# A change to a kernel

A Trainium2 kernel in raw Bass. Each change is traced through the code before it is run; then its result is given, and at the end why.

## The inputs

From the reference program:

~~~python
D_MODEL = 1024
BATCH = 1
SEQ = 512
DEPTH = 2
HEAD_DIM = 64
N_MEM = 256
MEM_HEADS = 4
MEM_WIDTH = MEM_HEADS * HEAD_DIM
RWKV_HEADS = 12
RWKV_WIDTH = RWKV_HEADS * HEAD_DIM
DECAY_LORA = 64
AAA_LORA = 64
GATE_LORA = 128
SHIFT_WIDTH = 3 * RWKV_WIDTH + DECAY_LORA + AAA_LORA + GATE_LORA
A_IN_WIDTH = SHIFT_WIDTH + MEM_WIDTH
A_OUT_WIDTH = RWKV_WIDTH + MEM_WIDTH
DIL_GROUPS = ((128, 1), (512, 4), (2048, 16))
DIL_HEADS_PER_GROUP = 4
DIL_HEADS = DIL_HEADS_PER_GROUP * len(DIL_GROUPS)
DIL_WIDTH = DIL_HEADS * HEAD_DIM
DIL_BLOCK = 128
B_IN_WIDTH = DIL_WIDTH + MEM_WIDTH
B_OUT_WIDTH = DIL_HEADS_PER_GROUP * HEAD_DIM + MEM_WIDTH
D_FF = 2816
CONV_WIDTH = 3
ROPE_THETA = 10000.0
RMS_EPS = 1e-6
LNX_EPS = 64e-5
NEG_INF = -1e30
N_A = DEPTH // 2
N_B = DEPTH - N_A
kernel_name = "yoco_rwkv7_dilated_memory_convffn"
~~~

The reference program's inputs, by name, type and shape:

~~~text
x: float32 [1, 512, 1024]
mem: float32 [1, 256, 1024]
attn_norm: float32 [2, 1024]
a_w_in: float32 [1, 1024, 2816]
a_mu: float32 [1, 2560]
a_w0: float32 [1, 768]
a_w2: float32 [1, 64, 768]
a_a0: float32 [1, 768]
a_a2: float32 [1, 64, 768]
a_g2: float32 [1, 128, 768]
a_k_k: float32 [1, 768]
a_k_a: float32 [1, 768]
a_r_k: float32 [1, 12, 64]
a_lnx_w: float32 [1, 768]
a_lnx_b: float32 [1, 768]
a_w_out: float32 [1, 1024, 1024]
kv_norm: float32 [1024]
kv_w: float32 [1024, 1536]
kv_k_norm: float32 [64]
b_w_in: float32 [1, 1024, 1024]
b_q_norm: float32 [1, 64]
b_w_out: float32 [1, 512, 1024]
mem_norm: float32 [2, 1024]
mem_w_kv: float32 [2, 1024, 512]
mem_q_norm: float32 [2, 64]
mem_k_norm: float32 [2, 64]
ffn_norm: float32 [2, 1024]
ffn_w_up: float32 [2, 1024, 5632]
ffn_conv_w: float32 [2, 3, 5632]
ffn_conv_b: float32 [2, 5632]
ffn_w_down: float32 [2, 2816, 1024]
~~~

## The kernel

This version passes the check below. Parts that the changes do not touch are left out, as marked.

~~~python
from contextlib import ExitStack
import numpy as np
import concourse.bass as bass
from concourse import mybir
F32 = mybir.dt.float32
F32R = mybir.dt.float32r
ALU = mybir.AluOpType
ACT = mybir.ActivationFunctionType
AX = mybir.AxisListType
P = 128
HP = P // 2
T = 512
D = 1024
KD = D // P
# ... lines 15 to 22 left out
LEVELS = 5
FF = 2816
FT = FF // P
RES = 4
# ... lines 27 to 38 left out
N_SPLIT = N_OUTA + SLOTS
# ... lines 40 to 79 left out
def trunk(nc, xT, memT, consts, params, ropes, masks, w_small, w_mem, w_pairs, w_ring, outT):
    ctx = ExitStack()
    with ctx:
# ... lines 83 to 85 left out
        def sem(name):
            if name not in made:
                made[name] = ctx.enter_context(nc.semaphore(name))
            return made[name]
# ... lines 90 to 127 left out
        with ExitStack() as dilated_layer:
# ... lines 129 to 139 left out
            with ExitStack() as outputs:
                out_b_mem_hi = tensor(outputs, "out_b_mem_hi", [P, 2, T], F32R)
            b_raw = tensor(dilated_layer, "b_raw", [P, 2, T])
            with ExitStack() as outputs:
                out_b_dil_hi = tensor(outputs, "out_b_dil_hi", [P, 2, T], F32R)
                out_b_dil_lo = tensor(outputs, "out_b_dil_lo", [P, 2, T], F32R)
# ... lines 146 to 149 left out
            with ExitStack() as outputs:
                out_b_mem_lo = tensor(outputs, "out_b_mem_lo", [P, 2, T], F32R)
# ... lines 152 to 402 left out
        def _(pe):
            def mm(out, lhsT, rhs, first=True, last=True):
                return nc.tensor.matmul(out, lhsT, rhs, start=first, stop=last, skip_group_check=True)
# ... lines 406 to 423 left out
            def quarter(out, j, g, first, last):
# ... lines 425 to 427 left out
                for b in range(2):
# ... lines 429 to 433 left out
                    q = mm(out, q_lo[:, w, ks], h_hi[:, k, :], False, last and b == 1)
# ... lines 435 to 549 left out
            def inverse_y(j, v, post):
                pe.wait_ge(sem("ct"), LEVELS * j + (v + 1 - LEVELS))
                if v == 0:
                    pe.wait_ge(sem("x_one"), j)
                    if post:
                        pe.wait_ge(sem("yc"), j - 1)
                    if j < PAIRS:
                        pe.wait_ge(sem("w_sig"), j + 1)
                else:
                    pe.wait_ge(sem("dx_add"), LEVELS * j + (v - LEVELS))
                for hh in range(2):
                    for c in range(CP):
                        for p in range(2):
                            at = (hh * CP + c) * CHUNK
                            q = mm(bank[Y_BANKS[hh]][head(p), at:at + CHUNK], CT[head(p), v * 2 + hh, c, :], X[head(p), hh, c, :])
                    q.then_inc(sem("cx_mm"), 1)
# ... lines 566 to 671 left out
            def step(j, front, back, post, fill):
                if front:
# ... lines 674 to 687 left out
                for v in range(LEVELS):
                    if back:
                        inverse_y(j, v, post)
                        inverse_d(j, v)
                    fill(2 + 2 * v)
                    if v == 2 and front:
# ... lines 694 to 711 left out
                if front:
                    gram(j, 0)
                if back:
                    if front:
# ... lines 716 to 721 left out
                for c in range(1, NCH):
                    if back and c < NCH - 1:
                        chain(j, c)
                    if front and c == 1:
# ... lines 726 to 730 left out
                    if front and c == 2:
                        to_tokens(j, 1, lambda c: vx[:, c * P:(c + 1) * P], "shifted", 3 * j + 5, "d2", 2 * j + 2)
                    if front and c == 3:
                        gram(j, 1)
                    if front and c == 4:
                        to_tokens(j, 0, pieces(Bf), "bf", j + 1, "tok_sb", 3 * j + 1)
                    if front and c == 5:
                        to_tokens(j, 1, pieces(AR[:, 0, :, :]), "ar", 2 * j + 2, "tok_sb", 3 * j + 2)
                    if not front:
# ... lines 740 to 785 left out
            def out_slices(m, ks, last):
                n = N_OUTA + m
                split_ready(n)
                for i, k in enumerate(ks):
# ... lines 790 to 795 left out
                    q = mm(o, w_lo[:, n % 2, cs], out_high[k], False, last and i == len(ks) - 1)
# ... lines 797 to 850 left out
                for r in range(RES):
                    for m in (0, KD - 1):
                        q = mm(bank[7][:, 2 * r:2 * r + 2], residues(y[:, m, :])[:, r, :], ones[:, 0:2], m == 0, m > 0)
                q.then_inc(sem("x_ss"), 1)
            def scale_to_features(u):
                pe.wait_ge(sem("hn_wide"), u - U_Q + 1)
                if u >= U_Q + 2:
                    pe.wait_ge(sem("hn_done"), u - 1)
                for r in range(RES):
                    q = nc.tensor.transpose(bank[6 + u % 2][:, r * P:(r + 1) * P], residues(tok_wide(u))[:, r, :], ident)
                q.then_inc(sem("hn_tr"), 1)
            def values_to_tokens(i):
                pe.wait_ge(sem("v_raw"), i + 1)
                if i == 0:
                    pe.wait_ge(sem("hn_done"), U_END - 1)
                else:
                    pe.wait_ge(sem("v_ev"), i)
                for r in range(RES):
                    q = nc.tensor.transpose(bank[6][:, r * P:(r + 1) * P], residues(b_raw[:, i % 2, :])[:, r, :], ident)
                q.then_inc(sem("v_mm2"), 1)
            def scores(n):
                r, i, _ = step_of(n)
                rs = slice(r * P, (r + 1) * P)
                if n:
                    pe.wait_ge(sem("da_sm"), 2 * n)
                else:
                    pe.wait_ge(sem("ma_exp"), 4 * 2 * RES)
                    pe.wait_ge(sem("ma_pt"), 2 * 2 * RES)
                for q in range(3):
                    for b in range(2):
                        keys = kT[head(b), 2 * q + i, :] if q == 0 else kT[head(b), 2 * q + i, rs]
                        o = bank[2 * b][:, :] if q == 0 else bank[2 * b + 1][:, (q - 1) * P:q * P]
                        m = mm(o, qT[head(b), 2 * q + i, rs], keys)
                        if q == 2:
                            m.then_inc(sem(f"da_sc{b}"), 1)
            for s in range(20):
                def behind(k):
                    if k == 2 and s == 1:
                        token_sums()
                    if k == 2 and 2 <= s - 2 < QK_TILES:
                        scale_to_features(unit(s - 2))
                    if k == 3 and 0 <= s - 1 < QK_TILES:
                        head_sums(unit(s - 1))
                    v = s - QK_TILES
                    if k == 1 and 0 <= v < RES:
                        mem_scores(1, v)
                    if k == 2 and 2 <= v:
                        mem_outputs(1, v - 2)
                    if k == 3 and v >= 1:
# ... lines 900 to 907 stand in the diff
                    pe.wait_ge(sem("v_raw"), s - 1 - QK_TILES)
                elif 2 <= s < QK_TILES:
                    pe.wait_ge(sem("hn_sqd"), unit(s - 2) + 1)
                b = s % 2 if s < QK_TILES else 4 + s % 2
                q = split_product(bank[b][:, :], n, b_hi, b_lo, KD, between=behind,
# ... lines 913 to 918 stand in the diff
                pe.wait_ge(sem("da_pn"), 2 * n + 2)
# ... lines 920 to 928 stand in the diff
                                                sm[n % 3][:, b, q * P:(q + 1) * P], ident)
                    if (b, qs[0]) != (0, 4):
                        m.then_inc(sem("da_tr"), 1)
            def outputs(n):
                r, i, p = step_of(n)
                pe.wait_ge(sem("da_pt"), 2 * n + 2)
                pe.wait_ge(sem("da_ptv"), n + 1)
                if n:
                    pe.wait_ge(sem("da_y"), n)
                else:
                    pe.wait_ge(sem("ma_y"), 2 * RES)
                for q in range(6):
                    for b in range(2):
                        s = 2 * i + b + (4 * (q - 3) if q >= RES else 0)
                        at = weight_block(b, q)
                        m = mm(bank[7][head(b), 0:P], vtok[:, q if q < RES else r, s * HD:(s + 1) * HD],
                               pT[:, p, at:at + P], q == 0, q == 5)
                        if q == 5:
                            m.then_inc(sem("da_o"), 1)
            def out_b_slice(m, i):
                n, b, k = N_OUTB + m // 2, m % 2, OUT_B_ORDER[i]
                ks = slice((4 * b + k) * P, (4 * b + k + 1) * P)
                high, low = out_b_operand(k)
                o = bank[out_bank(3, m)][:, :]
                mm(o, w_hi[:, n % 2, ks], high, i == 0, False)
                mm(o, w_hi[:, n % 2, ks], low, False, False)
                return mm(o, w_lo[:, n % 2, ks], high, False, i == 3)
            def out_b_memory(m):
                split_ready(N_OUTB + m // 2)
                for i in range(2):
# ... lines 959 to 976 stand in the diff
                for i in range(2 if m < 4 else 0, 4):
                    if m == 0:
                        pe.wait_ge(sem("y_split"), KD + i + 1)
                    q = out_b_slice(m, i)
                q.then_inc(used if m % 2 else sem("out_half"), 1)
            mlp(1, 5 * KD)
        @block.scalar
        def _(act):
            def root(out, in_, count, eps):
                return nc.scalar.activation(out, in_, ACT.Sqrt, bias=eps, scale=1.0 / count)
            def copy(out, in_):
                return nc.scalar.activation(out, in_, ACT.Copy)
            act.wait_ge(sem("tables_in"), 32)
            act.wait_ge(sem("derived"), 3)
            nc.scalar.activation(derived[:, PAIRS * NPAR:PAIRS * NPAR + 2], par[:, MU_WA:MU_WA + 2], ACT.Identity,
                                 scale=-1.0, bias=ones[:, 0:1]).then_inc(sem("derived"), 1)
            def input_high(k):
                act.wait_ge(sem("x_in" if k < 4 else "x_rest_in"), 16)
                nc.scalar.activation(h_hi[:, k, :], y[:, k, :], ACT.Identity, scale=col(G_ATTN0 + k)).then_inc(sem("in_hi"), 1)
            def weights_high(g):
                if g % 4 == 0:
                    act.wait_ge(landed[g // 4], 16)
                o = g - QSLOTS
                if o >= 0 and o % 4 == 3:
                    act.wait_ge(used, o // 4 + 1)
                elif o >= 0:
                    act.wait_ge(sem("q_used"), 3 * (o // 4) + o % 4 + 1)
                copy(q_hi[:, g % QSLOTS, :], ring[:, g // 4, (g % 4) * QW:(g % 4 + 1) * QW]).then_inc(sem("q_high"), 1)
            def query_out(i):
                act.wait_ge(used, N_QM0 + i + 1)
                nc.scalar.activation(qm_a[:, i, :], bank[i][:, :], ACT.Identity, scale=col(G_MQ0))
                nc.scalar.activation(qm_sq[:, i, :], bank[i][:, :], ACT.Square).then_inc(sem("hn_sqd"), 1)
            for g in range(4):
                input_high(2 * g)
                weights_high(g)
                input_high(2 * g + 1)
            for g in range(4, 8):
                weights_high(g)
                for k in range(2 * g - 8, 2 * g - 6):
                    nc.scalar.activation(x_sq[k], y[:, k, :], ACT.Square).then_inc(sem("xsq"), 1)
            query_out(0)
            act.wait_ge(sem("mem_in"), 32)
            for k in range(KD):
                if k % 4 == 0:
                    weights_high(8 + k // 4)
                nc.scalar.activation(memh[0][:, k, :], memx[:, k, :], ACT.Square).then_inc(sem("msq"), 1)
            query_out(1)
            for g in range(10, 15):
                weights_high(g)
# ... lines 1026 to 1091 left out
                    act.wait_ge(sem("ma_o"), g)
                for t in range(2):
                    act.wait_ge(sem("ma_tr"), 2 * g + t + 1)
                    copy(mem_turned[l][:, t, :, :], bank[b + t][:, :].rearrange("p (h u) -> p h u", u=P)).then_inc(sem("ma_pt"), 1)
            def mem_output(l, c):
                g = RES * l + c
                act.wait_ge(sem("ma_o"), g + 1)
                for i in range(2):
                    q = copy(mem_result(l, i, c), bank[mem_banks[l][2]][:, i * P:(i + 1) * P])
                q.then_inc(sem("ma_y"), 1)
            for i in range(2):
                mem_exps(0, i)
                memory_value(1, i)
            def bchunks(a):
                return a.rearrange("p (c t) -> p c t", t=CHUNK)
            def inverse_y(j, v):
                for hh in range(2):
                    act.wait_ge(sem("cx_mm"), 2 * (LEVELS * j + (v + 1 - LEVELS)) + hh - 1)
                    copy(flat(Y1[:, hh, :, :]), bank[Y_BANKS[hh]][:, hh * CP * CHUNK:(hh + 1) * CP * CHUNK]).then_inc(sem("y1_sb"), 1)
            def state(j, c):
                if c == 1:
                    act.wait_ge(sem("n_mm"), j)
                    act.wait_ge(sem("fs"), j)
                else:
                    act.wait_ge(sem("st_mm"), (NCH - 2) * j + (c + 1 - NCH))
                b = (c - 1) % 2
                nc.scalar.activation(S[:, c, :], bank[6 + b][:, (c - 1) // 2 * HD:((c - 1) // 2 + 1) * HD], ACT.Identity,
                                     scale=fS[:, c - 1:c]).then_inc(sem("s_up"), 1)
            def own_part(dst, b, j, k, sig):
                nc.scalar.activation(dst, bank[b][:, :], ACT.Identity, scale=dcol(j, k)).then_inc(sem(sig), 1)
            def step(j, front, back, post):
                if front:
                    act.wait_ge(sem("lora_mm"), 2 * j + 1)
                    if back:
                        act.wait_ge(sem("cc"), j)
                    nc.scalar.activation(lw[:, :, 1:], bchunks(bank[0][:, :]), ACT.Sigmoid, bias=pcol(j, PW0))\
                        .then_inc(sem("w_sig"), 1)
                    act.wait_ge(sem("lora_mm"), 2 * j + 2)
                    if back:
                        act.wait_ge(sem("bb"), j)
                    nc.scalar.activation(aa, bank[1][:, :], ACT.Sigmoid, bias=pcol(j, PA0)).then_inc(sem("a_sig"), 1)
                    if not back:
                        mem_turned_out(0, 0)
                        mem_exps(0, 2)
                if post:
                    act.wait_ge(sem("yc"), j - 1)
                    nc.scalar.activation(flat2(ysq), flat2(yc), ACT.Square).then_inc(sem("y_sq"), 1)
                if front:
                    act.wait_ge(sem("a_sig"), j + 1)
# ... lines 1141 to 1146 stand in the diff
                        act.wait_ge(sem("bf"), j)
                        act.wait_ge(sem("fs"), j)
# ... lines 1149 to 1155 stand in the diff
                    act.wait_ge(sem("y_sum"), 2 * j - 2)
                    root(ysd, ysd, HD, lnx_eps).then_inc(sem("y_sd"), 1)
                if front:
                    act.wait_ge(sem("krv_mm"), 3 * j + 1)
                    if back:
                        act.wait_ge(sem("rk"), j)
                    own_part(kx, KRV_BANKS[0], j, MUK, "own")
                    if not back:
                        mem_output(0, 0)
                        mem_turned_out(0, 1)
                        mem_exps(0, 3)
                if back:
                    inverse_y(j, 1)
                if front:
                    act.wait_ge(sem("shifted"), 3 * j + 3)
                    nc.scalar.activation(kkr, kx, ACT.Identity, scale=pcol(j, KKP)).then_inc(sem("kkr"), 1)
                    act.wait_ge(sem("kkr"), j + 1)
                    if back:
                        act.wait_ge(sem("kkss_mm"), j)
                    nc.scalar.activation(sc1, kkr, ACT.Square).then_inc(sem("kk_sq"), 1)
                    if not back:
                        mem_output(0, 1)
                        mem_turned_out(0, 2)
                if back:
                    inverse_y(j, 2)
                if post:
                    act.wait_ge(sem("yt_mm"), j - 1)
                    nc.scalar.activation(yln, bank[6][:, :], ACT.Identity, scale=pcol(j - 2, LNW), bias=pcol(j - 2, LNB))\
                        .then_inc(sem("y_ln"), 1)
                if back:
                    act.wait_ge(sem("g_mm"), j)
                    if post:
                        act.wait_ge(sem("y_out"), j - 1)
                    copy(gate, bank[6][:, :]).then_inc(sem("g_sb"), 1)
                if front:
                    act.wait_ge(sem("krv_mm"), 3 * j + 2)
                    own_part(rx, KRV_BANKS[1], j, MUR, "own")
                    if not back:
                        mem_output(0, 2)
                        mem_turned_out(0, 3)
                if back:
                    inverse_y(j, 3)
                    inverse_y(j, 4)
                if front:
                    act.wait_ge(sem("krv_mm"), 3 * j + 3)
                    if back:
                        act.wait_ge(sem("bonus"), j)
                    own_part(vx, KRV_BANKS[2], j, MUV, "own")
                    if not back:
# ... lines 1205 to 1210 left out
                    state(j, 2)
                if front:
                    act.wait_ge(sem("tok_mm"), 4 * j + 1)
                    copy(flat(Ktok), bank[0][:, :]).then_inc(sem("tok_sb"), 1)
                if back and not front:
                    split(N_SPLIT)
                if back:
                    state(j, 3)
                if back and not front:
                    split(N_SPLIT + 1)
                if front:
                    act.wait_ge(sem("tok_mm"), 4 * j + 2)
                    copy(flat(Vtok), bank[1][:, :]).then_inc(sem("tok_sb"), 1)
                if back:
                    state(j, 4)
                    state(j, 5)
                    state(j, 6)
                if front:
                    act.wait_ge(sem("tok_mm"), 4 * j + 4)
                    copy(WA[:, :, :, 1, :], bank[1][:, :].rearrange("p (c h d) -> p h c d", h=2, d=HD)).then_inc(sem("tok_sb"), 1)
                if back:
                    state(j, 7)
            def split(n):
                if n >= N_END:
                    return
                i, w = n % SLOTS, width(n)
                if n < N_MLP0 - 1:
                    act.wait_ge(sem(f"wp_in{n - N_SPLIT}"), 16 * (PAIRS + 1))
                elif n < N_MLP0:
                    act.wait_ge(sem("ws_in"), 16 * (PAIRS + 1))
                else:
                    act.wait_ge(landed[i], 16 * (n // SLOTS))
                if n >= N_SPLIT + 2:
                    act.wait_ge(used, n - 1)
                copy(w_hi[:, n % 2, 0:w], weights_of(n, w)).then_inc(sem("w_hi"), 1)
            act.wait_ge(sem("zeroed"), 1)
            step(0, True, False, False)
            step(1, True, True, False)
            for j in range(2, PAIRS):
                step(j, True, True, True)
            step(PAIRS, False, True, True)
            step(PAIRS + 1, False, False, True)
            def gained_high(gain, k, hi=b_hi):
                nc.scalar.activation(hi[:, k, :], x[:, k, :], ACT.Identity, scale=col(gain + k)).then_inc(sem("in_hi"), 1)
            def squares(n0, e, slots):
                for m in range(KD):
                    n = n0 + int(slots * (m + 1)) + 1
                    due = (slots == 1 or m % 2 == 1) and n >= N_SPLIT + 2
                    if e == 2:
# ... lines 1260 to 1272 stand in the diff
            copy(out_high[PAIRS - 1], y[:, PAIRS - 1, :]).then_inc(sem("in_hi"), 1)
            squares(N_OUTA, 0, 1)
            def tap(l, tile, k):
                return par[:, bass.ds(4 * tile + (G_CONV + l * 2 * FT * 4 + k), 1)]
            def mlp(l):
                for half in range(2):
                    up, down = mlp_tiles(l, half)
                    g0 = FT * l + HALF * half
                    def up_pair(p, q):
                        b = (g0 + q) % 2
                        for s in range(2):
                            split_at(p, up + 2 + s, q)
                            if half == 0 and q == 0 and s == 0:
                                stream_root(2 * l + 1)
                            act.wait_ge(sem("up_read"), 2 * p + (2 * g0 + s + 1))
                            if s == 0 and (not isinstance(p, int) or g0 + p >= 2):
                                act.wait_ge(sem("z"), p + (g0 - 1))
                            tile = 2 * p + (2 * HALF * half + s)
                            nc.scalar.activation(conv[:, 2 * b + s, :], up_raw[:, 2 * b + s, :], ACT.Identity,
                                                 scale=tap(l, tile, 2), bias=tap(l, tile, 3)).then_inc(sem("conv_own"), 1)
                        act.wait_ge(sem("conv_gate"), p + (g0 + 1))
                        nc.scalar.activation(silu[:, b, :], conv[:, 2 * b, :], ACT.Silu).then_inc(sem("silu"), 1)
                        act.wait_ge(sem("z_raw"), p + (g0 + 1))
                        copy(z_hi[:, bass.ds(p, 1), :], z_raw[:, b, :].unsqueeze(1)).then_inc(sem("z_hi"), 1)
                    mlp_pairs(act, up_pair)
                    squares(down, 3 * l + 1 + half, 1)
            def split_at(p, n0, q):
                n = n0 + 2 * q
                i, w = n % SLOTS, width(n)
                if isinstance(p, int):
                    return split(n)
                turn = (n0 + 2 * q) // SLOTS
                act.wait_ge(landed[i], 8 * (p - q) + 16 * turn)
                act.wait_ge(used, 2 * p + (n0 - 1))
                copy(w_hi[:, n % 2, 0:w], ring[:, i, 0:w]).then_inc(sem("w_hi"), 1)
            mlp(0)
            act.wait_ge(sem("sq_sum"), 2 * (KD - 2))
            def heads_raw(u):
                act.wait_ge(used, N_QM1 + u - U_QM1 + 1)
                if u >= U_Q + 2:
                    act.wait_ge(sem(f"turned{u % 2}"), 64 * ((u - U_Q) // 2))
                    act.wait_ge(sem("rope_cos"), u - U_Q - 1)
                if u >= U_QM1 + 2:
                    act.wait_ge(sem("hn_ss"), u - 1)
                gain = col(G_MQ1 if u < U_Q else G_QN if u < U_K else G_KN)
                dst = residues((qm_b if u < U_Q else b_raw)[:, u % 2, :])
                src = by_residue(bank[u % 2][:, :])
                nc.scalar.activation(dst, src, ACT.Identity, scale=gain)
                nc.scalar.activation(residues(squares_of(u)), src, ACT.Square).then_inc(sem("hn_sqd"), 1)
# ... lines 1322 to 1335 left out
                    nc.scalar.activation(sm[n % 3][:, b, :], sm[n % 3][:, b, :], ACT.Exp, bias=stats(1, p, b), scale=HD ** -0.5,
                                         accum_out=stats(2, p, b)).then_inc(sem("da_exp"), 1)
            for s in range(20):
                if s == 1:
                    act.wait_ge(sem("x_eps"), 2)
                    root(tok_rstd, bank[7][:, 0:8], D, rms_eps).then_inc(sem("x_sd"), 1)
                if s == 7:
                    for k in range(6):
                        act.wait_ge(sem("b_read"), k + 1)
                        gained_high(G_KV, k)
                if 0 <= s - 1 < QK_TILES:
                    token_root(unit(s - 1))
                if s == 7:
                    for k in range(6, KD):
                        if k < KD - 1:
                            act.wait_ge(sem("b_read"), k + 1)
                        else:
                            act.wait_ge(used, N_QM1 + 8)
                        gained_high(G_KV, k)
                v = s - QK_TILES
                if v == 5:
                    exps(0)
                if v >= 2:
                    mem_output(1, v - 2)
                if 0 <= v < RES:
                    mem_exps(1, v)
                if 1 <= v <= RES:
                    mem_turned_out(1, v - 1)
                if v < 0:
                    heads_raw(unit(s))
                else:
                    values_raw(v)
                split(N_QM1 + s + 2)
                if v == 5:
                    act.wait_ge(sem("ma_y"), 2 * RES)
                    act.wait_ge(sem("v_mm2"), 6)
                    for k in range(2, 4):
                        operand_high(k)
            def weights(n):
                p = n % 2
                if n >= 2:
                    act.wait_ge(sem("da_o"), 2 * (n - 1))
                for b, at in ((0, 0), (1, 8 * P)):
                    act.wait_ge(sem("da_tr"), 3 * n + (1, 3)[b])
                    copy(pT[:, p, at:at + T], bank[(4, 6)[b]][:, :]).then_inc(sem("da_pt"), 1)
            def output(n):
                r, i, _ = step_of(n)
                act.wait_ge(sem("da_o"), 2 * n + 2)
                copy(by_residue(y[:, i, :])[:, r, :], bank[7][:, 0:P]).then_inc(sem("da_y"), 1)
# ... lines 1385 to 1393 stand in the diff
                operand_high(k)
            squares(N_OUTB, 3, 0.5)
            mlp(1)
        @block.vector
        def _(dve):
            V = nc.vector
            V.memset(epsb[:, 0:1], RMS_EPS).then_inc(sem("derived"), 1)
            V.memset(epsb[:, 1:2], LNX_EPS).then_inc(sem("derived"), 1)
            dve.wait_ge(sem("tables_in"), 32)
            V.tensor_scalar(derived[:, 0:PAIRS * NPAR], par[:, G_PAIR:G_END], -1.0, 1.0, ALU.mult, ALU.add)\
                .then_inc(sem("derived"), 1)
            def scaled(dst, src, gain, by, sig):
                return V.scalar_tensor_tensor(out=dst, in0=src, scalar=gain, in1=by, op0=ALU.mult, op1=ALU.mult)\
                    .then_inc(sem(sig), 1)
            def stream_rstd(e):
                dve.wait_ge(sem("x_sd"), e + 1)
                V.reciprocal(rstd[:, :], rstd[:, :]).then_inc(sem("x_rc"), 1)
                dve.wait_ge(sem("x_rc"), e + 2)
            def lower(dst, src, high, sig):
                V.tensor_tensor(dst, src, high.bitcast(F32), ALU.subtract).then_inc(sem(sig), 1)
            def split(n, like=None):
                if isinstance(n, int) and n >= N_END:
                    return
                like = n if like is None else like
                w = width(like)
                dve.wait_ge(sem("w_hi"), n - (N_SPLIT - 1))
                lower(w_lo[:, like % 2, 0:w], weights_of(like, w), w_hi[:, like % 2, 0:w], "w_lo")
            def head_norm(u, gain):
                raw, _, rs, n = heads_of(u)
                dve.wait_ge(sem("hn_sd"), u + 1)
                V.reciprocal(rs, rs).then_inc(sem("hn_rc"), 1)
                dve.wait_ge(sem("hn_rc"), u + 1)
                l, i = u // U_MK1, u % 2
                scaled(mem_k[:, l, i, :], raw, col(gain), rs, "hn_done")
            def gained_low(gain, k, at, hi=b_hi, lo=b_lo):
                dve.wait_ge(sem("in_hi"), KD + at + k + 1)
                V.scalar_tensor_tensor(out=lo[:, k, :], in0=x[:, k, :], scalar=col(gain + k), in1=hi[:, k, :].bitcast(F32),
                                       op0=ALU.mult, op1=ALU.subtract).then_inc(sem("h_ready"), 1)
            for k in range(KD):
                dve.wait_ge(sem("in_hi"), k + 1)
                V.scalar_tensor_tensor(out=h_lo[:, k, :], in0=y[:, k, :], scalar=col(G_ATTN0 + k), in1=h_hi[:, k, :].bitcast(F32),
                                       op0=ALU.mult, op1=ALU.subtract).then_inc(sem("h_ready"), 1)
            for k in range(1, KD):
                dve.wait_ge(sem("xsq"), k + 1)
                if k > 1:
                    dve.wait_ge(sem("x_acc"), k - 1)
                V.tensor_tensor(acc, x_sq[0] if k == 1 else acc, x_sq[k], ALU.add).then_inc(sem("x_acc"), 1)
            def token_eps(b, e, n):
                dve.wait_ge(sem("x_ss"), e)
# ... lines 1443 to 1504 left out
            def inverse_add(j, v):
                dve.wait_ge(sem("dx_mm"), LEVELS * j + (v + 1 - LEVELS))
                last = v == LEVELS - 1
                xf = blocks(flat2(XT if last else X), v, int(last))
                V.tensor_tensor(xf, bank[5][:, 0:T // 2].rearrange("p (n b) -> p n b", b=2 << v), xf, ALU.add)\
                    .then_inc(sem("dx_add"), 1)
                if not last:
# ... lines 1512 to 1515 left out
            def step(j, front, back, post):
# ... lines 1517 to 1528 left out
                if front:
# ... lines 1530 to 1548 left out
                if front:
# ... lines 1550 to 1557 left out
                if front:
# ... lines 1559 to 1570 left out
                if front:
# ... lines 1572 to 1582 left out
                if front:
# ... lines 1584 to 1594 left out
                if front:
# ... lines 1596 to 1605 left out
                if front:
# ... lines 1607 to 1617 left out
                if front:
# ... lines 1619 to 1639 left out
            def residual(n0, e, slots):
                for m in range(KD):
# ... lines 1642 to 1651 left out
                    due = (slots == 1 or m % 2 == 1) and n >= N_SPLIT + 2
                    if due and m < KD - 1:
# ... lines 1654 to 1660 left out
                    if due and m == KD - 1:
# ... lines 1662 to 1729 left out
            def values_scaled(i):
                dve.wait_ge(sem("v_mm2"), i + 1)
                V.tensor_tensor(vtok[:, :, i * P:(i + 1) * P], residues(bank[6][:, :]),
                                tok_rstd[:, 0:8:2].unsqueeze(2).to_broadcast([P, RES, P]), ALU.mult).then_inc(sem("v_ev"), 1)
            def masked(n, b):
                r, _, p = step_of(n)
                if b == 0 and n >= 2:
                    dve.wait_ge(sem("da_exp"), 2 * (n - 1))
                if b == 0 and n >= 3:
                    dve.wait_ge(sem("da_tr"), 3 * (n - 2))
                if n == 0:
                    dve.wait_ge(sem("tables_in"), 64)
                dve.wait_ge(sem(f"da_sc{b}"), n + 1)
                V.tensor_tensor_reduce(sm[n % 3][:, b, :], psum[:, 2 * b:2 * b + 2, :].rearrange("p b t -> p (b t)")[:, 0:6 * P],
                                       mask[:, r, :], 1.0, -3e38, ALU.add, ALU.max, stats(0, p, b)).then_inc(sem("da_sm"), 1)
            def softmax_bound(n):
                p = n % 2
                dve.wait_ge(sem("da_sm"), 2 * n + 2)
                V.tensor_scalar(stats(1, p), stats(0, p), -HD ** -0.5, None, ALU.mult).then_inc(sem("da_nb"), 1)
            def normalised(n):
                p = n % 2
                dve.wait_ge(sem("da_exp"), 2 * n + 2)
                V.reciprocal(stats(3, p), stats(2, p)).then_inc(sem("da_rd"), 1)
                dve.wait_ge(sem("da_rd"), n + 1)
                for b in range(2):
                    V.tensor_scalar(sm[n % 3][:, b, :], sm[n % 3][:, b, :], stats(3, p, b), None, ALU.mult).then_inc(sem("da_pn"), 1)
            def weights(n):
                if n >= 2:
                    dve.wait_ge(sem("da_o"), 2 * (n - 1))
                dve.wait_ge(sem("da_tr"), 3 * n + 2)
                V.tensor_copy(pT[:, n % 2, T:2 * T], bank[5][:, :]).then_inc(sem("da_ptv"), 1)
            def operand_low(i):
                k = OUT_B_ORDER[i]
                dve.wait_ge(sem("in_hi"), 5 * KD + 1 + i + 1)
                lower(out_b_operand(k)[1], y[:, k, :], out_b_operand(k)[0], "y_split")
            for s in range(20):
                if s == 1:
                    token_rms()
                v = s - QK_TILES
                if 0 <= v < RES:
                    mem_bound(1, v)
                if 2 <= s - 2 < QK_TILES:
                    head_scaled(unit(s - 2))
                if s == 7:
                    for k in range(3):
                        gained_low(G_KV, k, 3 * KD + 1)
                if 0 <= s - 1 < QK_TILES:
                    head_scale(unit(s - 1))
                if s == 7:
                    for k in range(3, KD):
                        gained_low(G_KV, k, 3 * KD + 1)
                if v >= 1:
                    values_scaled(v - 1)
# ... lines 1783 to 1795 stand in the diff
                    operand_low(1)
                if n + 2 < 2 * RES:
# ... lines 1798 to 1803 stand in the diff
            operand_low(2)
            operand_low(3)
            residual(N_OUTB, 3, 0.5)
            mlp(1, 0)
        @block.gpsimd
        def _(pool):
            G = nc.gpsimd
            def split_quarter(j, g):
                t = g // 4
                w = (g if j is None else Q0 + g) % QSLOTS
                if g % 4 == 0 and j is not None:
                    pool.wait_ge(sem(f"wp_in{t}"), 16 * (j + 1))
                if j is None:
                    pass
                elif g == QSLOTS - 1 and j == 0:
                    pool.wait_ge(used, N_OUTA)
                elif g == QSLOTS - 1:
                    pool.wait_ge(sem("krv_mm"), 3 * j)
                elif (g - QSLOTS) % 4 == 3:
                    pool.wait_ge(sem("krv_mm"), 3 * j + (g - QSLOTS) // 4 + 1)
                else:
                    o = g - QSLOTS
                    pool.wait_ge(sem("q_used"), 9 * j + (3 * N_OUTA + 3 * (o // 4) + o % 4 + 1))
                src = ring[:, t, (g % 4) * QW:(g % 4 + 1) * QW]
                n = g if j is None else Q0 + 12 * j + g
                if j is not None:
                    G.tensor_tensor(q_hi[:, w, :], src, ones[:, 0:1].to_broadcast([P, QW]), ALU.mult)\
                        .then_inc(sem("q_high"), 1)
                pool.wait_ge(sem("q_high"), n + 1)
                G.tensor_tensor(q_lo[:, w, :], src, q_hi[:, w, :].bitcast(F32), ALU.subtract).then_inc(sem("q_split"), 1)
            for g in range(Q0):
                split_quarter(None, g)
            for k in range(KD):
                pool.wait_ge(sem("in_hi"), KD + k + 1)
                G.tensor_tensor(h_lo[:, k, :], y[:, k, :], h_hi[:, k, :].bitcast(F32), ALU.subtract).then_inc(sem("h_ready"), 1)
            G.memset(flat(lw)[:, 0:NCH * PAD:PAD], 0.0).then_inc(sem("zeroed"), 1)
            for g in range(QSLOTS):
                split_quarter(0, g)
            pool.wait_ge(sem("mv_mm"), 4)
            G.tensor_copy(tri_d[:, :, :, 0, :], tri.unsqueeze(1).unsqueeze(1).to_broadcast([P, 2, CP, P]))
            def every(a):
                return a.unsqueeze(1).unsqueeze(1).to_broadcast([P, 2, CP, CHUNK])
            def step(j, front, back, post):
                if front:
                    for g in range(QSLOTS) if back else ():
                        split_quarter(j, g)
                if back:
                    pool.wait_ge(sem("e_neg"), j)
                    if post:
# ... lines 1853 to 1865 left out
                def quarter(g):
                    if front:
# ... lines 1868 to 1882 left out
                if front:
# ... lines 1884 to 1891 left out
                if front:
# ... lines 1893 to 2062 left out
~~~

## The check

Each version is built for the chip and then run in the instruction-level simulator with its race detector on. The run must end, and the outputs must be finite and agree with the reference within bounds. A version can fail by a data race, a semaphore race, a deadlock, NaN or inf, wrong values, a read of memory that it has not written, or a refusal by the build. The simulator fills memory that was never written with NaN and refuses most reads of bytes that still belong to an earlier tile. The race detector takes semaphore waits and drains, with what follows from them, as order. Queue order serves between TensorE's matmuls and transposes, except in the row-tile case below; on another engine it does not order a compute instruction's write after an earlier compute instruction's read, whatever the distance. It also counts as data races, when nothing orders them, two engines on one PSUM bank and 32-partition quadrant, reads included; two matmuls from different row tiles of one tiling mode into one bank and quadrant; and two Pool instructions in which different Q7 cores both read or both write the same 16 partitions, the cores being counted from each operand's start partition. A wait on an engine's compute instruction covers its earlier compute instructions. Most reads of SBUF or PSUM bytes last written under another tensor's name are refused, padding included.

## Change 1, to the kernel above

~~~diff
--- before.py
+++ after.py
@@ -900,8 +900,8 @@
                         values_to_tokens(v - 1)
                     if k == 6 and 1 <= v <= RES:
                         mem_turn(1, v - 1)
-                    if k in (3, 7) and v == 5:
-                        scores(k // 7)
+                    if k == 3 and v == 5:
+                        scores(0)
                 n = N_QM1 + s
                 split_ready(n)
                 if s - 2 >= QK_TILES:
@@ -913,6 +913,7 @@
                                   ready=("h_ready", (3 if s == 0 else 4) * KD + 1) if s in (0, 8) else None,
                                   read="b_read" if s == 7 else None)
                 q.then_inc(used, 1)
+            scores(1)
             values_to_tokens(5)
             def weights(n):
                 p = n % 2
@@ -920,9 +921,9 @@
                 if n:
                     pe.wait_ge(sem("da_pt"), 2 * n)
                     pe.wait_ge(sem("da_ptv"), n)
-                else:
-                    pe.wait_ge(sem("v_ev"), 6)
                 for b, qs in ((0, range(0, 4)), (0, range(4, 6)), (1, range(4, 6)), (1, range(0, 4))):
+                    if n == 0 and (b, qs[0]) == (1, 0):
+                        pe.wait_ge(sem("v_ev"), 6)
                     for q in qs:
                         at = weight_block(b, q)
                         m = nc.tensor.transpose(psum[:, 4:7, :].rearrange("p b t -> p (b t)")[:, at:at + P],
@@ -959,18 +960,25 @@
                     if m == 0:
                         pe.wait_ge(sem("y_split"), KD + i + 1)
                     out_b_slice(m, i)
-            for n in range(2 * RES):
-                if n + 2 < 2 * RES:
+            last = 2 * RES - 1
+            for n in range(last - 1):
+                if n:
                     scores(n + 2)
                 weights(n)
-                if n >= 2 * RES - 2:
-                    pe.wait_ge(sem("da_sm"), 2 * 2 * RES)
-                    out_b_memory(n - 2 * RES + 2)
+                if n == 0:
+                    scores(n + 2)
                 if n:
                     outputs(n - 1)
-            for m in range(2, 4):
-                out_b_memory(m)
-            outputs(2 * RES - 1)
+            pe.wait_ge(sem("da_sm"), 2 * 2 * RES)
+            out_b_memory(0)
+            weights(last - 1)
+            outputs(last - 2)
+            out_b_memory(1)
+            weights(last)
+            outputs(last - 1)
+            out_b_memory(2)
+            outputs(last)
+            out_b_memory(3)
             for m in range(KD):
                 n = N_OUTB + m // 2
                 split_ready(n)
@@ -1141,6 +1149,9 @@
                     if back:
                         act.wait_ge(sem("k2"), j)
                     nc.scalar.activation(fa, aa, ACT.Identity, scale=pcol(j, KAP), bias=dcol(j, KAP)).then_inc(sem("fa"), 1)
+                if back:
+                    inverse_y(j, 0)
+                if front:
                     act.wait_ge(sem("cc"), j + 1)
                     if back:
                         act.wait_ge(sem("ar"), 2 * j)
@@ -1149,7 +1160,6 @@
                     nc.scalar.activation(e_pos, cc, ACT.Exp, scale=DECAY)
                     nc.scalar.activation(e_neg, cc, ACT.Exp, scale=-DECAY).then_inc(sem("e_neg"), 1)
                 if back:
-                    inverse_y(j, 0)
                     act.wait_ge(sem("w1_mm"), j)
                     copy(WA[:, :, :, 0, :], bank[7][:, :].rearrange("p (h c d) -> p h c d", h=2, d=HD)).then_inc(sem("w1_sb"), 1)
                 if post:
@@ -1260,13 +1270,13 @@
                         act.wait_ge(sem("x_up"), KD * e + m + 1)
                         gained_high(G_ATTN1, m)
                         nc.scalar.activation(residues(y[:, m, :]), by_residue(x[:, m, :]), ACT.Square).then_inc(sem("xsq"), 1)
-                    if due and (m == KD - 1 or e == 0):
+                    if due and (m == KD - 1 or e in (0, 3)):
                         split(n)
                     if e in (0, 3):
                         act.wait_ge(sem("x_up"), KD * e + m + 1)
                         gained_high((G_FFN0, G_FFN1)[e // 3], m, in_hi)
                         nc.scalar.activation(y[:, m, :], x[:, m, :], ACT.Square).then_inc(sem("xsq"), 1)
-                    if due and e and m < KD - 1:
+                    if due and e % 3 and m < KD - 1:
                         split(n)
             act.wait_ge(sem("y_out"), PAIRS)
             act.wait_ge(sem("r_in"), PAIRS)
@@ -1385,9 +1395,9 @@
             for n in range(2 * RES):
                 if n + 1 < 2 * RES:
                     exps(n + 1)
+                weights(n)
                 if n:
                     output(n - 1)
-                weights(n)
             output(2 * RES - 1)
             act.wait_ge(sem("da_y"), 2 * RES)
             for k in range(2):
@@ -1783,13 +1793,17 @@
                 if 0 <= v < RES:
                     mem_normalised(1, v)
                 if v == 5:
-                    for n in range(2):
-                        for b in range(2):
-                            masked(n, b)
-                        softmax_bound(n)
+                    for b in range(2):
+                        masked(0, b)
+                    softmax_bound(0)
+            normalised(0)
+            masked(1, 0)
             values_scaled(5)
+            masked(1, 1)
+            softmax_bound(1)
             for n in range(2 * RES):
-                normalised(n)
+                if n != 2 * RES - 2 and n:
+                    normalised(n)
                 if n == 1:
                     operand_low(0)
                 if n == 2:
@@ -1798,6 +1812,8 @@
                     masked(n + 2, 0)
                 weights(n)
                 if n + 2 < 2 * RES:
+                    if n + 2 == 2 * RES - 1:
+                        normalised(n + 1)
                     masked(n + 2, 1)
                     softmax_bound(n + 2)
             dve.wait_ge(sem("w_lo"), N_OUTB + 2 - N_SPLIT)
~~~

### Trace

1. Hunks in order.
 - PE: `scores(1)` moves from k==7 of the last product to after `q.then_inc(used, 1)` (banks 0-3, `da_sc*`).
 - PE `weights`: the `v_ev` 6 wait moves to the group (1, 0..3).
 - PE main loop: `weights(0)` precedes `scores(2)`; the tail is unrolled around `out_b_memory`.
 - ACT `step`: `inverse_y(j, 0)` rises above the `cc` wait (Y1, `cx_mm`, `y1_sb`).
 - ACT `squares`: e==3 splits before `gained_high`.
 - ACT loop: `weights(n)` before `output(n - 1)`.
 - DVE: `normalised(0)`, `masked(1, *)`, `values_scaled(5)` are reordered; `normalised(6)` moves into trip 5.

2. Start of the pipeline. The values stage has v = 0..5 over `range(20)`, so QK_TILES is 14 and s=19 is v=5. PE runs `scores(0)` at k==3. DVE does `masked(0, *)`, giving `da_sm` 2 and `da_nb` 1, so ACT's `exps(0)` (first in v==5) can go on. The s=19 product raises `used`, then `scores(1)` waits `da_sm` 2, then `values_to_tokens(5)` waits `v_raw` 6 and `v_ev` 5. ACT's `values_raw(5)` sits after `exps(0)`; DVE's `values_scaled(4)` sits before `masked(0)`. Could `normalised(0)`, now ahead of `values_scaled(5)`, close a ring? It needs `da_exp` 2 from `exps(0)`, which needs only `da_nb` 1. `masked(1, 0)` needs `da_sc0` 2, already queued on PE. ACT's `v_mm2` 6 wait before `operand_high` needs `values_to_tokens(5)`, which needs nothing later from ACT. No ring.

3. Banks at `scores(1)`. It writes banks 0-3, whose reader `masked(0, *)` is closed by `da_sm` 2. The s=19 product is in bank 4 + 1 = 5. `masked(1, 0)` reads banks 0-1 after the q==2, b==0 matmul; b==1 writes banks 2-3. Disjoint.

4. The moved `v_ev` wait. Groups land in bank 4 (b 0, q 0-3), bank 5 (both q 4-5) and bank 6 (b 1, q 0-3), as the copies `bank[(4, 6)[b]]` and `bank[5]` show. Do banks 4 and 5 still have readers? `values_raw(4)` and `(5)` read them, and PE itself has waited `v_raw` 6 in `values_to_tokens(5)`. Bank 6 is read by `values_scaled(5)`; its wait `v_ev` 6 still precedes the bank 6 transposes. `outputs(0)` reads `vtok` later on PE, so it is covered too. Whether pT overlays older bytes is in left-out lines; the only DVE work freed from the order is `values_scaled(5)`, on bank 6, tok_rstd and vtok.

5. PE trip 0: `weights(0)` needs `da_pn` 2 and `v_ev` 6. DVE order is normalised(0), masked(1,0), values_scaled(5), masked(1,1), so both come. Then `scores(2)` needs `da_sm` 4, given by masked(1,1). DVE trip 0 does masked(2,0) on `da_sc0` 3, weights(0) on `da_tr` 2, masked(2,1). PE trip 1: `scores(3)` needs `da_sm` 6; `weights(1)` needs `da_pn` 4, `da_pt` 2, `da_ptv` 1; `outputs(0)` the same `da_pt` 2 and `da_ptv` 1, and `ma_y` 8. ACT trip 0 gave exps(1) and both copies. Does the swapped ACT order jam? ACT weights(1) needs `da_tr` 6, issued before outputs(0); output(0) then needs `da_o` 2. Same order on both engines.

6. Middle trip, n=3. PE: `scores(5)` on `da_sm` 10 (masked(4), DVE trip 2); weights(3) on `da_pn` 8, `da_pt` 6, `da_ptv` 3; outputs(2) on `da_y` 2, which ACT's trip 2 output(1) gives. ACT weights(3) overwrites pT parity 1 after `da_o` 4, outputs(1). It holds.

7. DVE trip 5 and the tail. Order: normalised(5), masked(7,0), weights(5), normalised(6), masked(7,1), softmax_bound(7). normalised(6) waits `da_exp` 14: exps(6) in ACT trip 5, fed by softmax_bound(6) of DVE trip 4. Could its stats(3, 0) write race with normalised(4)'s reads? `da_exp` 14 follows `da_nb` 7, issued after normalised(4), so the semaphore orders it. Skips at n=0 and n=6 leave each index normalised once, in order, so `da_rd` and `da_pn` counts hold. sm[1] for masked(7) waits `da_tr` 15, the transposes of 4.

8. PE tail: the loop is n=0..5, with scores through 7. `da_sm` 16 needs masked(7,1), which needs normalised(6) and DVE weights(5) (`da_tr` 17, PE trip 5); nothing after the wait is needed. `out_b_memory(0)` reads `y_split` from operand_low(0) and (1), at DVE trips 1 and 2. N_OUTB's high half comes from ACT's `split(N_QM1 + s + 2)`; the unrolled order asks nothing more. weights(6) needs `da_pn` 14; outputs(5) needs `da_y` 5 from ACT trip 5; weights(7) needs `da_pn` 16, via exps(7) in ACT trip 6; outputs(6) needs `da_y` 6; outputs(7) needs `da_pt` 16, `da_y` 7. All are reached. `out_bank` is left out. The memory matmuls have no bank wait printed but `da_sm` 16, which frees banks 0-3; a late m=3 after outputs(7) only tightens order.

9. ACT `inverse_y(j, 0)` raised. Its wait at j=1, hh=0 is 2*1+0-1 = 1; hh=1 waits 2. Y1's earlier reader is PE's previous inverse_d, earlier on PE than the awaited matmul. Could the matmul need this step's `e_neg`, now issued later? PE's printed waits are `ct` 5(j-1)+1, `x_one` j, `yc` j-1 and `w_sig` j+1; the `w_sig` and `y_sq` work precede on ACT, and Pool's printed wait `e_neg` j is the previous step's. The producers of `ct` and `x_one`, and PE's lines before the loop, are left out; their counts belong to pair j-1. e_pos and e_neg keep `cc`, `ar`, `bf`, `fs`; `w1_mm` still precedes WA.

10. `squares`, e=3: due at m=1,3,5,7, n = N_OUTB+2 at m=1. `split` waits `used` N_OUTB+1, raised after PE's m=1, which needs no later ACT item. Is w_hi overwritten too soon? `used` covers PE's readers, and PE had waited for the low half. e=1,2,4,5 have e % 3 nonzero, so their later branch is unchanged; e=0 and 3 split once.

11. The riskiest new access is the transpose into banks 4 and 5 before `v_ev` 6, closed by PE's own `v_raw` 6 wait. The remaining doubt is the unseen producers behind `cx_mm` in step 9. The forecast is a pass.

Verdict before the run: it passes the check (chance of passing: 86 in 100).

### Result

The version passed the check. It also gave the right result on a Trainium2 chip.

## Why change 1 passed

A near version deadlocked:

~~~text
DeadlockException: Deadlock detected!
simulate(): machine quiescent with 6 timeline(s) still parked — deadlock:
  Core 0: PL waits for ACT, ACT waits for SP, SP waits for PL.
  The program has branches, so an instruction said to be still to come may never run.
  Core 0: PL is stuck at I-12204 (EventSemaphore, just before kernel.py:1946): silu (Sem236) is 11 and must be >= 12. ACT I-8422 (Activation, kernel.py:1304) would add 1, but comes 9 instructions after I-8408, where ACT is stuck; 14 more instructions would add to it.
[cut]
~~~

From that version to this one:

~~~diff
--- before.py
+++ after.py
@@ -1277,5 +1277,5 @@
                         gained_high((G_FFN0, G_FFN1)[e // 3], m, in_hi)
                         nc.scalar.activation(y[:, m, :], x[:, m, :], ACT.Square).then_inc(sem("xsq"), 1)
-                    if due and e == 2 and m < KD - 1:
+                    if due and e % 3 and m < KD - 1:
                         split(n)
             act.wait_ge(sem("y_out"), PAIRS)
~~~

The likeliest place to break was the rewritten guard in ACT's `squares`. `split(n)` makes the high half of a weight slot and adds one to `w_hi`. DVE's `split` waits on that count with `dve.wait_ge(sem("w_hi"), n - (N_SPLIT - 1))`, so every due slot needs one call.

The calls give e = 0, 1, 2, 3, 4 and 5, since `mlp` passes `3 * l + 1 + half`. Values 0 and 3 split in the first branch, through `e in (0, 3)`. Values 1, 2, 4 and 5 rely on `if due and e % 3 and m < KD - 1:`, and `m == KD - 1` goes to the first branch. Each due slot is therefore split exactly once.

The near version had `e == 2` there. With e = 1, slots m = 0 to 6 got no split: seven `w_hi` increments were lost after the first half of `mlp(0)`. Its message fits: `silu` stands at 11, half of FT = 22, and must be at least 12, while ACT waits for SP. Likely ACT sits in a `split` waiting on `landed`, which SP's loads raise; the printed message gives that instruction only by its number, I-8408. The rule comes from the code: a counted wait is met only if every counted increment is issued.

The trace in hindsight. One clause is false: step 4 calls `values_scaled(5)` the only DVE work freed from the order, but `masked(1, 0)` and `masked(1, 1)` now also follow `normalised(0)`, so `da_pn` 2 no longer covers them. That is harmless, since they read banks 0-3 and write `sm[1]`, while the transposes of `weights(0)` read `sm[0]` and write banks 4-6. Step 10 decided it: it found that e = 1, 2, 4 and 5 keep the later branch and that "e=0 and 3 split once"; the near version lost the first of these for e = 1, 4 and 5. It closed this in one line, without naming the lost `w_hi` counts as the danger. Step 9 rested on left-out lines for the producers of `ct` and `x_one` and for PE's `inverse_d`; step 8 on the left-out `out_bank`. The pass shows that neither stopped this version in the simulator, and the separate chip run gave the right result. The near version's deadlock does not point to either of those two places, because it differs only in the `squares` guard.

To carry over. When calls that feed a counted semaphore move between two guarded branches, list every value the selector takes at its call sites, and check that each due slot meets exactly one branch.
